# A change to a kernel

A Trainium2 kernel in Tile. Each change is traced through the code before it is run; then its result is given, and at the end why.

## The inputs

From the reference program:

~~~python
D_MODEL = 1024
BATCH = 1
SEQ = 512
DEPTH = 1
CHUNK = 64
N_HEADS_A = 4
HEAD_DIM_A = 64
WIDTH_A = N_HEADS_A * 2 * HEAD_DIM_A
Q_BLOCK = 128
N_HEADS_B = 8
HEAD_DIM_B = 64
WIDTH_B = N_HEADS_B * HEAD_DIM_B
N_PREV_CHUNKS = 8
REL_CLIP = 128
IN_COLS = 3 * WIDTH_A + 3 * WIDTH_B + 2 * D_MODEL
N_EXPERTS = 32
TOP_K = 4
D_FF = 1024
SWIGLU_ALPHA = 1.702
SWIGLU_LIMIT = 7.0
EXPERT_BLOCK = 128
DEEPNORM_ALPHA = (2 * DEPTH) ** 0.25
DEEPNORM_BETA = (8 * DEPTH) ** -0.25
LN_EPS = 1e-5
HEAD_DIM = D_MODEL // 16
NSA_HEADS = 6
NSA_KV_GROUPS = 2
NSA_HPG = NSA_HEADS // NSA_KV_GROUPS
CMP_BLOCK = 32
CMP_STRIDE = 16
CMP_HIDDEN = 2 * HEAD_DIM
SLC_BLOCK = 64
SLC_TOPN = 16
WINDOW = 512
NSA_QBLOCK = 64
FORCE_BONUS = 1000.0
NEG_BIG = -1e30
LB_FLOOR = 1e-30
SB_HEADS = 4
SB_QBLOCK = 128
HG_HEADS = 6
HG_KDIM = HEAD_DIM
HG_VDIM = HEAD_DIM
HG_CHUNK = 64
NUM_BUCKETS = 32
MAX_DISTANCE = 128
D_NSA = NSA_HEADS * HEAD_DIM
D_KV = NSA_KV_GROUPS * HEAD_DIM
D_SB = SB_HEADS * HEAD_DIM
def setup_inputs(seed=0):
    out = dict(first_inputs(seed))
    for name, value in second_inputs(seed + 1).items():
        if name != "x":
            out[name + "_2"] = value
    return out
def setup_inputs(seed=0):
    import zlib
    import numpy as np
    out = dict(_drawn_inputs(seed))
    spreads = {}
    factors = {'b_gate': 8.0,
     'lambda_q1': 24.477,
     'lambda_k1': 3.869,
     'lambda_q2': 4.906,
     'lambda_k2': 6.718,
     'subln_w': 5.452,
     'rel_bias': 8.0,
     'w_branch_b': 3.459,
     'b_router': 8.0,
     'b_exp_in': 8.0,
     'b_exp_out': 8.0,
     'cmp_pos_2': 8.0,
     'w_ck1_2': 5.547,
     'w_ck2_2': 5.529,
     'hg_norm_w_2': 5.943,
     'rel_bias_2': 5.089,
     'ln_b_2': 2.667}
    for name, (base, spread) in spreads.items():
        noise = np.random.default_rng([zlib.crc32(name.encode()), seed]).standard_normal(out[name].shape)
        drawn = base * np.exp(spread * noise) if base else spread * noise
        out[name] = jnp.asarray(drawn.astype(out[name].dtype))
    for name, factor in factors.items():
        out[name] = (out[name] * factor).astype(out[name].dtype)
    return out
~~~

## The kernel

This version passes the check below. Parts that the changes do not touch are left out, as marked.

~~~python
from contextlib import ExitStack, contextmanager
import numpy as np
import concourse.bacc as bacc
import concourse.bass as bass
import concourse.mybir as mybir
import concourse.tile as tile
from concourse._compat import with_exitstack
from concourse.bass_utils import run_bass_kernel_spmd
F32 = mybir.dt.float32
FR = mybir.dt.float32r
BF = mybir.dt.bfloat16
I32 = mybir.dt.int32
U32 = mybir.dt.uint32
AF = mybir.ActivationFunctionType
OP = mybir.AluOpType
AX = mybir.AxisListType
NEG = -1.0e30
ALPHA = 2.0 ** 0.25
NS, NH = 17, 10
LL = 4, 3
CE = 24
LP = 1
SM = 4
XO = "g0123"
MA, ME, MP, MV = 8, 14, 24, 34
HO, HI = 6, 3
W2 = 25
L2 = 1, 1
WC = 3
PV = (0,)
QT = "S"
MB = 0
SE = 12
PG = ()
FI = -1
RP = 1
HP = 50
F1, F2, F3 = "svpbqc", "h", "z"
WS, WN, WZ = 34, 78, 50
ZO = 3, 0, 1, 4, 2
FL, FS = 9, 3
RQ, LQ, S2 = 0, 0, 1
PO = ()
HK = ()
NL = "aAzZxyvw"
CH = "zZ"
# ... lines 47 to 53 stand in the diff
RL, RS = 3, 2
def mix_in(main, fill, nm, nf):
    i = j = 0
    for _ in main:
        i += 1
        while j * nm < i * nf:
            j += 1
            if next(fill, 1):
                break
    for _ in fill:
        pass
def weave(*gs):
    gs = [[0.0, 1.0 / n, g] for g, n in gs]
    while gs:
        x = min(gs, key=lambda x: x[0])
        x[0] += x[1]
        if next(x[2], 1):
            gs.remove(x)
        else:
            yield
class K:
    def __init__(self, tc, ctx, a, out, dbg):
        self.tc, self.nc, self.a, self.out, self.dbg = tc, tc.nc, a, out, dbg
        E = ctx.enter_context
        self.const = E(tc.tile_pool(name="const", bufs=1))
        self.S = E(tc.tile_pool(name="S", bufs=NS))
        self.W = E(tc.tile_pool(name="W", bufs=2))
        self.P = E(tc.tile_pool(name="P", bufs=2, space=bass.MemoryType.PSUM))
        self.D = E(tc.tile_pool(name="D", bufs=1, space=bass.MemoryType.DRAM))
        self.n = self.nsc = 0
        self.ws_init()
    def uid(self, s):
        self.n += 1
        return f"{s}_{self.n}"
    def slot(self, shape, dt=FR, name="s", tag=None):
        small = tag == "H" if tag else int(np.prod(shape[1:])) <= 1024
        return self.S.tile(shape, dt, name=self.uid(name), tag="H" if small else "S", bufs=NH if small else NS)
    def ps(self, shape, tag, bufs):
        return self.P.tile(shape, F32, name=self.uid(tag), tag=tag, bufs=bufs)
    def mm(self, shape=(128, 512)):
        return self.ps(list(shape), "mm", 4)
    def tp(self, shape=(128, 4, 128)):
        return self.ps(list(shape), "tp", 2)
    def sc(self, shape=(128, 512)):
        return self.ps(list(shape), "sc", 2)
    def scm(self):
        self.nsc += 1
        return self.mm() if SM and self.nsc % SM == 0 else self.sc()
    def w(self, shape, dt, tag, bufs=2):
        return self.W.tile(shape, dt, name=self.uid(tag), tag=tag, bufs=bufs)
    def mm3(self, out, l, r, start, stop, **kw):
        (lh, ll), (rh, rl) = l, r
        mm = self.nc.tensor.matmul
        mm(out, lh, rh, start=start, stop=False, **kw)
        mm(out, lh, rl, start=False, stop=False, **kw)
        return mm(out, ll, rh, start=False, stop=stop, **kw)
    def mm3s(self, ops, start, stop):
        for x, y in ((0, 0), (0, 1), (1, 0)):
            for out, l, r in ops:
                self.nc.tensor.matmul(out, l[x], r[y], start=start and x == y, stop=stop and x == 1)
    def split(self, src, hi, lo, scale=1.0, eng=None):
        nc = self.nc
        h = nc.scalar.activation(hi, src, AF.Copy, scale=scale)
        if scale == 1.0:
            l = (eng or nc.vector).tensor_tensor(lo, src, f(hi), op=OP.subtract)
        else:
            l = nc.vector.scalar_tensor_tensor(lo, src, scale, f(hi), op0=OP.mult, op1=OP.subtract)
        return h, l
    @contextmanager
    def behind(self, *ins):
        here = self.nc.cur_bb.bb.instructions
        with ExitStack() as st:
            for i in ins:
                if i is not None and any(x is i.ins for x in here):
                    st.enter_context(self.tc.issue_after(i.ins))
            yield
    def ws_init(self):
        self.plan, self.raws, self.ready = [], [], []
        self.ws_ld = self.ws_sp = self.ws_used = 0
        self.last_hi = self.last_lo = None
# ... lines 134 to 148 left out
    def ws_pump(self, nl, ns):
# ... lines 150 to 158 left out
        while self.ws_sp < min(ns, self.ws_ld):
# ... lines 160 to 167 left out
            self.last_hi, self.last_lo = self.split(raw, hi, lo, eng=self.nc.gpsimd if self.ws_sp - self.moe_at in PO else None)
# ... lines 169 to 202 left out
    def ln(self, x, g, b, out, kind, pool=1):
# ... lines 204 to 221 left out
        for i, sl in enumerate(sls):
            nc.scalar.activation(out[:, sl], x[:, sl], AF.Identity, scale=r[:, 1:2], bias=r[:, 2:3])
# ... lines 224 to 232 left out
    def block1(self):
# ... lines 234 to 331 left out
        def attn_a(u):
            qk, vt = units.pop(u), vts.pop(u)
            slope = 2.0 ** (-8.0 * (u + 1) / 4)
            bias = self.w([128, 512], F32, "bias", 3)
            nc.gpsimd.tensor_scalar(bias, self.dist, slope, None, op0=OP.mult)
            nc.gpsimd.memset(bias[0:64, 448:512], -NEG)
            o = self.mm()
            aT = self.slot([128, 4, 512], F32, "aT")
            vc = slice((u % 2) * 128, (u % 2) * 128 + 128)
            def finish(i, p0):
                self.pT(p0, i, aT[:, i, :])
                yield
                self.pv(o, i, lambda kt: vt[:, kt, vc], aT[:, i, :])
            last = None
            for i in range(4):
                kl = (i + 1) * 128
                (p0, s0), (p1, s1) = scores(qk, i, (bias, bias))
# ... lines 349 to 364 left out
            nc.scalar.activation(sq, ss, AF.Sqrt, scale=1.0 / 128, bias=self.eps)
# ... lines 366 to 369 left out
        def attn_b(j):
# ... lines 371 to 373 left out
            for s in range(2):
                hd = 2 * j + s
                bias = self.w([128, 512], F32, "bias", 3)
                nc.gpsimd.tensor_copy(bias[:, 0:256], nrb0[:, hd:hd + 1].to_broadcast([128, 256]))
                nc.scalar.dma_start(bias[:, 256:512], bass.AP(tensor=rbd.tensor, offset=rbd.offset + 384 * hd + 127,
                                                              ap=[[8 * 384 - 1, 128], [1, 256]]))
                nc.gpsimd.memset(bias[0:64, 448:512], -NEG)
                biases.append(bias)
            aTs = [self.slot([128, 4, 512], F32, "aT") for _ in range(2)]
# ... lines 383 to 406 left out
        def gate(n):
# ... lines 408 to 413 left out
            nc.scalar.activation(gts[jj][:, t, x, :], ps, AF.Tanh, scale=0.5, bias=hbg[:, j:j + 1])
# ... lines 415 to 508 left out
        self.look_l, self.look_s = OL, OS
# ... lines 510 to 513 left out
        h1d = self.D.tile([512, 1024], F32, name="h1d")
        self.h1d = h1d
        self.accd = self.D.tile([512, 1024], F32, name="accd")
        h1s, self.x0 = [], None
        self.oh0 = self.w([128, 4, 128], F32, "bias", 3)
        def sink(i, h1):
# ... lines 520 to 522 left out
            nc.scalar.dma_start(h1d[tk, :], h1)
# ... lines 524 to 526 left out
            if i == 3:
                with self.behind(self.last_mm):
# ... lines 529 to 604 left out
    def oh4(self, ixf):
        oh = self.w([128, 4, 32], F32, "oh4", 1)
        self.nc.vector.tensor_tensor(oh, self.iota32[:, None, :].to_broadcast([128, 4, 32]),
                                     ixf[:, :, None].to_broadcast([128, 4, 32]), op=OP.is_equal)
        return oh
# ... lines 610 to 617 left out
    def route(self, i):
# ... lines 619 to 626 left out
        ix = self.w([128, 8], U32, "ix")
        nc.vector.max_index(out=ix, in_max=mx, in_values=lg)
        ixf = self.ixf[:, i, :]
        nc.vector.tensor_copy(ixf, ix[:, 0:4])
        oh = self.oh4(ixf)
        sel = self.selb[:, i, :]
        with nc.allow_low_precision("ones and zeros"):
            nc.vector.tensor_reduce(out=sel, in_=oh.rearrange("p j e -> p e j"), axis=AX.X, op=OP.add)
# ... lines 635 to 650 left out
    def gates_of(self):
        nc, mx, ixf = self.nc, self.mx, self.ixf
        TT = nc.vector.tensor_tensor
        g4 = self.w([128, 4, 4], F32, "g4", 1)
        TT(g4, mx[:, :, 0:4], mx[:, :, 0:1].to_broadcast([128, 4, 4]), op=OP.subtract)
        nc.scalar.activation(g4, g4, AF.Exp)
        sm = self.w([128, 4], F32, "gsm", 1)
        nc.vector.tensor_reduce(out=sm, in_=g4, axis=AX.X, op=OP.add)
        nc.vector.reciprocal(sm, sm)
        TT(g4, g4, sm[:, :, None].to_broadcast([128, 4, 4]), op=OP.mult)
        p = self.w([128, 512], F32, "p", 4)
        oh = p.rearrange("p (i j e) -> p i j e", i=4, j=4)
        TT(oh, self.iota32[:, None, None, :].to_broadcast([128, 4, 4, 32]),
           ixf[:, :, :, None].to_broadcast([128, 4, 4, 32]), op=OP.is_equal)
        TT(oh, oh, g4[:, :, :, None].to_broadcast([128, 4, 4, 32]), op=OP.mult)
        nc.vector.tensor_reduce(out=self.G, in_=oh.rearrange("p i j e -> p i e j"), axis=AX.X, op=OP.add)
        self.split3(self.G, self.V[:, :, :, 2:5], p[:, 0:128].rearrange("p (i e) -> p i e", i=4))
# ... lines 668 to 685 left out
    def moe_xg(self):
        xg = self.slot([128, 2, 1024], F32, "xg")
        self.xg = [xg[:, i, :] for i in range(2)]
        for x in self.xg:
# ... lines 690 to 714 left out
    def ohT(self, e):
        nc, oh, tp = self.nc, self.onehot(e), self.tp()
        for i in range(4):
            nc.tensor.matmul(tp[:, i, :], oh[:, i, :], self.identb, start=True, stop=True)
# ... lines 719 to 721 left out
    def parts(self, e):
        return [self.V[:, i, e, :] for i in range(4)]
    def onehot(self, e, tag="oh"):
        oh = self.w([128, 4, 128], BF, tag, 3 if tag == "bias" else 1)
        self.last_oh = self.nc.vector.tensor_tensor(oh, self.iota1[:, None, :].to_broadcast([128, 4, 128]),
                                     self.posm[:, :, e:e + 1].to_broadcast([128, 4, 128]), op=OP.is_equal)
        return oh
    def index_mm(self, e, oh):
        ps = self.tp()
        for i in range(4):
            self.nc.tensor.matmul(ps[:, 0, :5], oh[:, i, :], self.V[:, i, e, :], start=i == 0, stop=i == 3)
        return ps
    def index_of(self, ps):
# ... lines 735 to 737 left out
        ix = self.w([128, 1], I32, "sx", 6)
        nc.vector.tensor_scalar(ix, sc[:, 1:2], self.pbig, None, op0=OP.add)
        return ix.bitcast(U32), sc[:, 4:5]
    def slots_of(self, oh, V):
        nc = self.nc
        ps = self.tp()
        for i in range(4):
            nc.tensor.matmul(ps[:, 0, :2], oh[:, i, :], V[i][:, 0:2], start=i == 0, stop=i == 3)
        ixf = self.w([128, 1], F32, "sxf")
        nc.vector.tensor_reduce(out=ixf, in_=ps[:, 0, 0:2], axis=AX.X, op=OP.add)
        ix = self.w([128, 1], I32, "sx", 6)
        nc.vector.tensor_scalar(ix, ixf, self.pbig, None, op0=OP.add)
        return ix.bitcast(U32)
    def gates_at(self, oh, V):
        nc = self.nc
        ps = self.tp()
        for i in range(4):
            nc.tensor.matmul(ps[:, 0, :3], oh[:, i, :], V[i][:, 2:5], start=i == 0, stop=i == 3)
# ... lines 756 to 758 left out
    def moe_gather(self, dst, src, ix):
        self.nc.gpsimd.indirect_dma_start(out=dst, out_offset=None, in_=src[:, :],
                                          in_offset=bass.IndirectOffsetOnAxis(ap=ix[:, 0:1], axis=0),
                                          bounds_check=511, oob_is_err=False)
        return dst
    def moe_sums(self, ix):
        y = self.slot([128, 1024], F32, "h4")
        return self.moe_gather(y, self.accd, ix)
    def t128(self, src, scale=1.0):
        xT = [self.slot([128, 8, 128], FR, "xT") for _ in range(2)]
        for _ in self.t128_in(xT, src, scale):
            pass
        return xT
    def t128_in(self, xT, src, scale=1.0, pairs=False):
        nc = self.nc
        for g in range(2):
            tp = self.tp()
            for k in range(4):
                c0 = k // 2 * 256 + k % 2
                nc.tensor.transpose(tp[:, k, :], src[g][:, c0:c0 + 255:2] if pairs else src[g][:, k * 128:(k + 1) * 128],
                                    self.ident)
            ks = slice(4 * g, 4 * g + 4)
            self.split(tp, xT[0][:, ks, :], xT[1][:, ks, :], scale)
            yield
    def moe_h(self, xT, ones, brow, get, hb=None, beside=None):
        nc = self.nc
        hb = hb or [self.mm() for _ in range(4)]
        for n in range(4):
            nc.tensor.matmul(hb[n], ones, brow[:, n * 512:(n + 1) * 512], start=True, stop=False)
        k = n = 0
        while k < 8:
            wh, wl = get()
            for c in range(0, wh.shape[1], 512):
                at = self.mm3(hb[n], (xT[0][:, k, :], xT[1][:, k, :]), (wh[:, c:c + 512], wl[:, c:c + 512]), False, k == 7)
                k, n = k + n // 3, (n + 1) % 4
                if beside and n == 0 and k < 8:
                    with self.tc.issue_after(at.ins):
                        next(beside, 0)
        for _ in beside or ():
            pass
        return hb
    def swiglu(self, hb):
        nc = self.nc
        r = []
        for n in range(2):
            t = self.w([128, 512], F32, "s", 2)
            u = self.w([128, 512], F32, "p", 4)
            with self.behind(self.last_hi):
                nc.scalar.activation(t, hb[n], AF.Tanh, scale=0.851)
                nc.scalar.activation(u, hb[2 + n], AF.Identity, bias=1.0)
            nc.vector.scalar_tensor_tensor(t, t, 1.0, hb[n], op0=OP.add, op1=OP.mult)
            nc.vector.tensor_scalar(u, u, 8.0, -6.0, op0=OP.min, op1=OP.max)
            nc.vector.scalar_tensor_tensor(u, t, GMAX, u, op0=OP.min, op1=OP.mult)
            r.append(u)
        return r
    def moe_y(self, aT, get, bank=None):
        yb = [(bank or self.sc)() for _ in range(2)]
        k = n = 0
        while k < 8:
            wh, wl = get()
            if len(wh.shape) == 3:
                wh, wl = (x.rearrange("p k c -> p (k c)") for x in (wh, wl))
            for c in range(0, wh.shape[1], 512):
                self.mm3(yb[n], (aT[0][:, k, :], aT[1][:, k, :]), (wh[:, c:c + 512], wl[:, c:c + 512]), k == 0, k == 7)
                k, n = k + n, 1 - n
        return yb
    def y_out(self, yb, y, ix, g):
        nc = self.nc
        with self.behind(self.last_lo):
            for n in range(2):
                ysl = y[:, n * 512:n * 512 + 512]
                nc.vector.scalar_tensor_tensor(ysl, yb[n], g, ysl, op0=OP.mult, op1=OP.add)
        nc.gpsimd.indirect_dma_start(out=self.accd[:, :], out_offset=bass.IndirectOffsetOnAxis(ap=ix[:, 0:1], axis=0),
                                     in_=y, in_offset=None, bounds_check=511, oob_is_err=False)
    def count(self):
        nc, c = self.nc, self.const
        pc = self.sc()
        for i in range(4):
            nc.tensor.matmul(pc[:, :32], self.onesb, self.selb[:, i, :], start=i == 0, stop=i == 3)
        self.xb = xb = c.tile([128, 32], F32, name="xb")
        nc.vector.tensor_scalar(xb, pc[:, :32], 128.0, None, op0=OP.is_gt)
        for n in (256.0, 384.0):
            nc.vector.scalar_tensor_tensor(xb, pc[:, :32], n, xb, op0=OP.is_gt, op1=OP.add)
        self.nx = c.tile([128, 2], F32, name="nx")
        nc.vector.tensor_reduce(out=self.nx[:, 0:1], in_=xb, axis=AX.X, op=OP.add)
# ... lines 844 to 853 stand in the diff
                cum, le, oe = t[:, 32:64], t[:, 64:96], t[:, 96:128]
                nc.vector.tensor_copy(jf, self.iota32[:, bass.ds(j, 1)])
                nc.vector.tensor_tensor_scan(cum, self.xb, self.iota32[:, 0:1].to_broadcast([128, 32]), 0.0, op0=OP.add, op1=OP.add)
                nc.vector.tensor_scalar(le, cum, jf, None, op0=OP.is_le)
                nc.vector.tensor_reduce(out=ef, in_=le, axis=AX.X, op=OP.add)
                nc.vector.tensor_tensor(le, le, self.xb, op=OP.mult)
                nc.vector.tensor_reduce(out=bf, in_=le, axis=AX.X, op=OP.add)
                nc.vector.tensor_tensor(bf, jf, bf, op=OP.subtract)
                nc.vector.tensor_scalar(bf, bf, 1.0, 128.0, op0=OP.add, op1=OP.mult)
                ei = self.w([128, 1], I32, "ovi", 1)
                nc.vector.tensor_copy(ei, ef)
                er = nc.sync.value_load(ei[0:1, 0:1], min_val=0, max_val=31)
                nc.vector.tensor_scalar(oe, self.iota32, ef, None, op0=OP.is_equal)
                pr = t[:, 128:256].rearrange("p (i e) -> p i e", i=4)
                pos = t[:, 4:8]
                oeb = oe[:, None, :].to_broadcast([128, 4, 32])
                nc.vector.tensor_tensor(pr, self.posm, oeb, op=OP.mult)
                nc.vector.tensor_reduce(out=pos, in_=pr, axis=AX.X, op=OP.add)
                nc.vector.tensor_scalar(pos, pos, bf, None, op0=OP.subtract)
                oh = self.w([128, 4, 128], BF, "oh", 1)
                nc.vector.tensor_tensor(oh, self.iota1[:, None, :].to_broadcast([128, 4, 128]),
                                        pos[:, :, None].to_broadcast([128, 4, 128]), op=OP.is_equal)
                V = self.w([128, 4, 5], BF, "ovV", 1)
                nc.vector.tensor_copy(V, self.V[:, :, 0, :])
                nc.vector.tensor_scalar(V[:, :, 0], pos, -1.0, self.pidx1, op0=OP.mult, op1=OP.add)
                nc.vector.tensor_tensor(pr, self.G, oeb, op=OP.mult)
                nc.vector.tensor_reduce(out=t[:, 12:16], in_=pr, axis=AX.X, op=OP.add)
# ... lines 881 to 887 stand in the diff
                e64 = self.w([64, 2], FR, "ove", 1)
                nc.vector.tensor_scalar(e64[:, 0:1], ecol[:64, :], ef[:64, :], None, op0=OP.is_equal)
                w1 = a["w_exp_in"][bass.ds(er, 1)].rearrange("o (k p) c -> p (o k) c", p=128)
                w2 = a["w_exp_out"][bass.ds(er, 1)].rearrange("o (k p) c -> p (o k) c", p=128)
                it = iter([w[:, k, c:c + 512] for w in (w1, w2) for k in range(8) for c in range(0, w.shape[2], 512)])
                def get():
                    raw, hi, lo = self.w([128, 512], F32, "bias", 3), self.w([128, 512], FR, "p", 4), self.w([128, 512], FR, "p", 4)
                    nc.sync.dma_start(raw, next(it))
                    self.split(raw, hi, lo)
                    return hi, lo
                hb = self.moe_h(xT, e64[:, 0:1].to_broadcast([64, 128]), self.bin[:64, :], get)
                aT = self.t128(self.swiglu(hb), 0.5)
                y = self.moe_sums(ix)
                self.y_out(self.moe_y(aT, get), y, ix, g)
    def moe(self):
        nc = self.nc
        self.look_l, self.look_s = LL
        self.ws_cap = self.moe_end
        if MB == 1:
            self.moe_bias()
        ix, xg, xT, gs, sums = {}, {}, {}, {}, None
        ohs = [None] * 3
        with self.behind(self.last_oh0):
            ohs[1] = self.onehot(1, "bias")
        with self.behind(self.last_oh0, self.last_oh):
# ... lines 913 to 922 stand in the diff
        def y_parts(e):
            yb = self.moe_y(aT, self.ws_get)
            yt, g = self.slot([128, 2, 1024], FR, "yt"), gs.pop(e)
            for n in range(2):
                nsl = slice(512 * n, 512 * n + 512)
                self.split(yb[n], yt[:, 0, nsl], yt[:, 1, nsl], g)
            return yt
        def gates():
            with self.behind(self.last_lo):
                self.gates_of()
        def beside(e):
            nonlocal aT
            if e == 0:
                with self.behind(self.last_lo):
                    ohs[0] = self.onehot(0, "bias")
                    ohs[2] = self.onehot(2, "bias")
                yield
                ix[0] = self.slots_of(ohs[0], self.parts(0))
                yield
                ix[2] = self.slots_of(ohs[2], self.parts(2))
                xg[2] = self.moe_gather(self.xg[0], self.h1d, ix[2])
                yield
                gates()
                yield
                yield
            elif r is not None:
                aT = [self.slot([128, 8, 128], FR, "xT") for _ in range(2)]
                yield from self.t128_in(aT, r, 0.5, True)
            if e < 31:
                x = xg.pop(e + 1)
                xT[e + 1] = [self.slot([128, 8, 128], FR, "xT") for _ in range(2)]
                yield from self.t128_in(xT[e + 1], [x[:, :512], x[:, 512:]])
            if 0 < e < 30:
                ps = self.index_mm(e + 2, oh)
                yield
                with self.behind(self.last_lo):
                    ix[e + 2], gs[e + 2] = self.index_of(ps)
                    xg[e + 2] = self.moe_gather(self.xg[e % 2], self.h1d, ix[e + 2])
            if e == 1:
                yield
# ... lines 963 to 979 stand in the diff
                self.look_s = LE
                self.acc_load()
                oT = [self.ohT(x) for x in (30, 31)]
                gT, b3 = self.out_bias()
            hb = self.moe_h(xT.pop(e), self.e64[:, e:e + 1].to_broadcast([128, 128]), self.bin, self.ws_get,
                            [x() for x in (self.sc, self.mm) * 2] if e == 1 else None, beside(e))
            r = self.swiglu(hb)
            if 0 < e < 31:
# ... lines 988 to 994 stand in the diff
                r = None
        self.ws_cap = self.moe_end + WC
        yt.append(y_parts(31))
        def last(i):
            ts = slice(128 * i, 128 * i + 128)
            for n in range(2):
                nsl = slice(512 * n, 512 * n + 512)
                ps = self.mm()
                nc.tensor.matmul(ps, gT[:, ts], b3[:, nsl], start=True, stop=False)
                for o, t in zip(oT, yt):
                    for x in range(2):
                        nc.tensor.matmul(ps, o[:, ts], t[:, x, nsl], start=False, stop=t is yt[1] and x == 1)
                av = self.acc[i // 2][:, i % 2, nsl]
                nc.vector.tensor_tensor(av, av, ps, op=OP.add)
        self.moe_last = last
    def softmax_exp(self, sc, kl, bias):
        nc = self.nc
        s = self.w([128, 512], F32, "s", 2)
        mn = self.w([128, 1], F32, "mn", 4)
        nc.vector.tensor_tensor_reduce(s[:, :kl], sc[:, :kl], bias, op0=OP.add, op1=OP.min, scale=1.0, scalar=3e38,
                                       accum_out=mn)
        p = self.w([128, 512], F32, "p", 4)
        sm = self.w([128, 1], F32, "sm", 6)
        nc.scalar.activation(p[:, :kl], s[:, :kl], AF.Exp, scale=-1.0, bias=mn, accum_out=sm)
        return p, sm
    def pT(self, p, i, aT):
        tp = self.tp()
        for kt in range(i + 1):
            self.nc.tensor.transpose(tp[:, kt, :], p[:, kt * 128:(kt + 1) * 128], self.ident)
        kl = 128 * i + 128
        self.nc.scalar.copy(aT[:, :kl], tp.rearrange("p k t -> p (k t)")[:, :kl])
    def pv(self, o, i, v, aT, start=True, stop=True):
        for kt in range(i + 1):
            self.nc.tensor.matmul(o[:, i * 128:(i + 1) * 128], v(kt), aT[:, kt * 128:(kt + 1) * 128],
                                  start=start and kt == 0, stop=stop and kt == i)
    def pv2(self, o, i, v, aT, start=True, stop=True):
        for kt in range(i + 1):
            for s in range(2):
                self.nc.tensor.matmul(o[64 * s:64 * s + 64, i * 128:(i + 1) * 128], v(s, kt), aT(s)[:, kt * 128:(kt + 1) * 128],
                                      start=start and kt == 0, stop=stop and kt == i)
    def block2_plan(self):
        w, a = self.a["w_in_2"], self.a
        c0 = 0
        for n in [512] + [128] * 10 + [256, 128, 18] + [128] * 7 + ["w_ck1_2", "w_cv1_2"] + [128] * 8:
            if isinstance(n, str):
                for x in range(2):
                    self.ws_add([128, 8, 128], (lambda r: r, a[n][1024 * x:1024 * x + 1024].rearrange("(k p) c -> p k c", p=128)),
                                joint=True)
            else:
                if n == 512:
                    self.ws_wide(w, c0)
                else:
                    self.ws_cols(w, c0, n)
                c0 += n
        for n in range(2):
            self.ws_wide(a["w_out_2"], n * 512)
    def block2_load(self):
        nc, c, a = self.nc, self.const, self.a
        cs = self.slot([128, 512], F32, "cst")
        nc.gpsimd.dma_start(cs, a["cst"][:, 0:512])
        lb = c.tile([128, 6, 3], F32, name="lb")
        nc.gpsimd.dma_start(lb[:, 0, :], a["hg_lb_2"])
        self.hnw = c.tile([128, 3], F32, name="hnw")
        nc.gpsimd.dma_start(self.hnw, a["hg_norm_w_2"])
        return cs, lb
    def block2_consts(self, cs, lb):
        nc, c, a = self.nc, self.const, self.a
        self.tmask = c.tile([128, 6, 64], mybir.dt.uint8, name="tmask")
        nc.vector.tensor_copy(self.tmask.rearrange("p a b -> p (a b)"), cs[:, :384])
        self.triI = c.tile([128, 128], F32, name="triI")
        nc.vector.tensor_copy(self.triI, cs[:, 384:512])
        tt, ts = nc.vector.tensor_tensor, nc.vector.tensor_scalar
        tt(lb[:, 1, :], lb[:, 0, :], lb[:, 0, :], op=OP.subtract)
        nc.scalar.activation(lb[:, 1, :], lb[:, 1, :], AF.Exp)
        nc.vector.reciprocal(lb[:, 2, :], lb[:, 1, :])
        tt(lb[:, 1, :], lb[:, 1, :], lb[:, 2, :], op=OP.mult)
        tt(lb[:, 1, :], lb[:, 1, :], lb[:, 1, :], op=OP.subtract)
        ts(lb[:, 2, :], lb[:, 1, :], 1e-30, None, op0=OP.max)
        ts(lb[:, 4, :], lb[:, 1, :], -1.0, 1.0, op0=OP.mult, op1=OP.add)
        nc.scalar.activation(lb[:, 5, :], lb[:, 4, :], AF.Ln)
        self.lb = lb
# ... lines 1076 to 1102 left out
    def block2(self):
# ... lines 1104 to 1299 left out
        def hgrn_in(j):
# ... lines 1301 to 1303 left out
            ACT(key, key, AF.Ln, bias=1.0)
            STT(key, f_, 0.0, key, op0=OP.min, op1=OP.subtract)
            ACT(lf, key, AF.Exp)
            ACT(lf, lf, AF.Ln, scale=lb[:, 4, j:j + 1], bias=lb[:, 2, j:j + 1])
            TT(key, key, f_, op=OP.subtract)
            ACT(key, key, AF.Exp, bias=lb[:, 5, j:j + 1])
# ... lines 1310 to 1362 left out
        def hgrn_out(j):
# ... lines 1364 to 1372 left out
            D = self.w([128, 4], F32, "hD")
# ... lines 1374 to 1419 left out
        def stick():
# ... lines 1421 to 1425 left out
            for j in range(2):
# ... lines 1427 to 1440 left out
                for l, z_ in zip(lr, z):
                    ACT(l, l, AF.Ln, bias=1.0)
# ... lines 1443 to 1474 left out
        def nsa():
# ... lines 1476 to 1499 left out
            for j in range(3):
                biases = []
                for s in range(2):
                    h = 3 * s + j
                    bias = self.w([128, 512], F32, "bias", 3)
                    nc.gpsimd.tensor_copy(bias[:, 0:256], self.t5f[:, h:h + 1].to_broadcast([128, 256]))
                    d = self.t5d
                    nc.sync.dma_start(bias[:, 256:512], bass.AP(tensor=d.tensor, offset=d.offset + 384 * h + 127,
                                                                ap=[[6 * 384 - 1, 128], [1, 256]]))
                    biases.append(bias)
# ... lines 1510 to 1517 left out
                def finish(i, br, ps):
                    aT = self.slot([128, 2, 512], F32, "aT")
                    for s, p0 in enumerate(ps):
                        self.pT(p0, i, aT[:, s, :])
                    yield
                    self.pv2(o, i, lambda s, kt: T["v"][:, br, kt, 64 * s:64 * s + 64], lambda s: aT[:, s, :],
# ... lines 1524 to 1555 left out
        def bias():
# ... lines 1557 to 1563 left out
        parts = {"s": P_stick, "v": P_v, "p": P_blocks, "c": P_compress, "q": P_nq, "b": bias, "h": P_zh, "z": P_z}
        fill = chain(P_fq(1), P_fq(2), *[parts[x]() for x in F1])
        mix_in(hgrn(), fill, 72, HF)
        st, ns = stick(), nsa()
        for _ in weave((chain(*[parts[x]() for x in F2]), W2), (some(st, SE), max(SE, 1))):
            pass
        for _ in weave((st, WS), (ns, WN), (chain(*[parts[x]() for x in F3]), WZ)):
# ... lines 1571 to 1585 left out
    def out_proj(self, mTh, mTl, res, hs, gn, bn, sink, kind, look=(OL2, OS2)):
# ... lines 1587 to 1683 left out
~~~

## The check

Each version is built for the chip and then run in the instruction-level simulator with its race detector on. The run must end, and the outputs must be finite and agree with the reference within bounds. A version can fail by a data race, a semaphore race, a deadlock, NaN or inf, wrong values, a read of memory that it has not written, or a refusal by the build. The simulator fills memory that was never written with NaN and refuses most reads of bytes that still belong to an earlier tile. Tile gives a tile its slot at its first write; tiles of one tag take their slots in the order in which the code first writes them, while other ready work may be reordered; a deadlock over slots is found when the kernel is built. The race detector takes semaphore waits and drains, with what follows from them, as order. Queue order serves between TensorE's matmuls and transposes, except in the row-tile case below; on another engine it does not order a compute instruction's write after an earlier compute instruction's read, whatever the distance. It also counts as data races, when nothing orders them, two engines on one PSUM bank and 32-partition quadrant, reads included; two matmuls from different row tiles of one tiling mode into one bank and quadrant; and two Pool instructions in which different Q7 cores both read or both write the same 16 partitions, the cores being counted from each operand's start partition. A wait on an engine's compute instruction covers its earlier compute instructions. Most reads of SBUF or PSUM bytes last written under another tensor's name are refused, padding included.

## Change 1, to the kernel above

~~~diff
--- before.py
+++ after.py
@@ -47,7 +47,7 @@
 LE = 1
 HF = 160
 GX = 10
-OL, OS, OL2, OS2, OE = 1, 1, 6, 0, 20
+OL, OS, OL2, OS2, OE = 1, 1, 6, 0, 0
 GMAX = 7.0 * (1.0 + float(np.tanh(7.0 * 0.851)))
 def f(ap):
     return ap.bitcast(F32)
@@ -844,10 +844,11 @@
         nxi = c.tile([128, 2], I32, name="nxi")
         nc.vector.tensor_copy(nxi[:, 0:1], self.nx[:, 0:1])
         self.nxi = nxi
-    def overflow(self, free):
+    def overflow(self):
         nc, a = self.nc, self.a
         n = nc.values_load(self.nxi[0:1, 0:1], min_val=0, max_val=16)
         with self.tc.If(n > 0):
+            self.gates_of()
             with self.tc.For_i(0, n, 1) as j:
                 t = self.slot([128, 256], F32, "ovf")
                 jf, ef, bf, ecol = (t[:, x:x + 1] for x in range(4))
@@ -881,7 +882,7 @@
                 self.split3(t[:, 12:16], V[:, :, 2:5], t[:, 16:20])
                 ix = self.slots_of(oh, [V[:, i, :] for i in range(4)])
                 g = self.gates_at(oh, [V[:, i, :] for i in range(4)])
-                x = self.moe_gather(self.xg[free], self.h1d, ix)
+                x = self.moe_gather(self.xg[0], self.h1d, ix)
                 xT = self.t128([x[:, :512], x[:, 512:]])
                 nc.vector.tensor_scalar(ecol, self.pidx, 32.0, -32.0, op0=OP.is_ge, op1=OP.mult)
                 nc.vector.tensor_tensor(ecol, ecol, self.pidx, op=OP.add)
@@ -913,10 +914,12 @@
             self.ws_pump(self.ws_used + FL, self.ws_used + FS)
         xT[0] = [self.slot([128, 8, 128], FR, "xT") for _ in range(2)]
         with self.behind(self.last_x0, self.last_oh):
+            self.count()
             for g in range(2):
                 _, lo = self.split(self.x0[g], *(x[:, 4 * g:4 * g + 4, :] for x in xT[0]))
             ix[1] = self.slots_of(ohs[1], self.parts(1))
             xg[1] = self.moe_gather(self.xg[1], self.h1d, ix[1])
+        self.overflow()
         aT = r = None
         def y(e):
             self.y_out(self.moe_y(aT, self.ws_get, self.mm if e == 0 else None), sums, ix.pop(e), gs.pop(e))
@@ -963,17 +966,14 @@
                 for x in range(3):
                     gs[x] = self.gates_at(ohs[x], self.parts(x))
         for e in range(32):
-            if e == OE:
-                self.overflow(e % 2)
             if 0 < e < 30:
                 with self.behind(self.last_lo):
                     oh = self.onehot(e + 2)
-            if e == CE:
-                b2 = self.block2_load()
-            if e == CE + 2:
-                self.block2_consts(*b2)
-            if e == 1:
-                self.count()
+            with self.behind(self.last_lo):
+                if e == CE:
+                    b2 = self.block2_load()
+                if e == CE + 4:
+                    self.block2_consts(*b2)
             if 0 < e < 31:
                 sums = self.moe_sums(ix[e - 1])
             if e == 31:
@@ -988,7 +988,7 @@
                 y(e - 1)
             if e == 31:
                 yt = [y_parts(30)]
-            if e in (OE - 1, 31):
+            if e == 31:
                 aT = [self.slot([128, 8, 128], FR, "xT") for _ in range(2)]
                 for _ in self.t128_in(aT, r, 0.5, True):
                     pass
~~~

### Trace

1. The hunks in order.
 - `OE` goes from 20 to 0.
 - `overflow(self, free)` becomes `overflow(self)`, with `self.gates_of()` first inside the `If`. This touches `self.G`, `self.V[..., 2:5]` and the tags `g4`, `gsm`, `p`.
 - The gather target `self.xg[free]` becomes `self.xg[0]`.
 - `self.count()` moves in front of the split of `x0` (one `sc` bank; const tiles `xb`, `nx`, `nxi`), and `self.overflow()` follows the gather of expert 1.
 - The loop loses the `OE` call and the `e == 1` count. `block2_load` and `block2_consts` go under `behind(self.last_lo)`, and the constants move from e = 26 to e = 28.
 - The early transpose at `OE - 1` goes; only e = 31 keeps it.

2. `OE`: could a remaining use give it meaning at 0? The diff removes `if e == OE` and `e in (OE - 1, 31)`. The printed lines hold no other use.

3. Gates: overflow now runs before `beside(0)` calls `gates()`. Who writes `G` and `V[..., 2:5]` before `nc.vector.tensor_copy(V, self.V[:, :, 0, :])` and `tensor_tensor(pr, self.G, oeb, ...)`? The new `gates_of()` writes `out=self.G` and splits it into `self.V[:, :, :, 2:5]`, inside the same `If` and in front of the `For_i`. Each path that reads these bytes has written them.

4. Does the second `gates_of` in `beside(0)` damage the first? It reads `mx`, `ixf` and `iota32`, and no printed line of it writes those. `g4` is a new tile each time, and `G` and `V` get the same values again. With n = 0 the first call is skipped and the second is the first real write, ahead of `gates_at` at e = 1 and `index_mm` at e = 1. Both paths end with valid gates. `self.G` may first be written inside the conditional, but the later call rewrites all of it outside before any outside read.

5. Columns 0 and 1 of `V`: expert 1's `slots_of` reads `V[i][:, 0:2]` before the `If`, so these are written earlier. Overflow copies all five columns and then overwrites columns 0 and 2 to 4 of its own `V`. Column 1 comes from that earlier write. `posm` is already read by `onehot(1, "bias")`.

6. Trip count: `values_load(self.nxi[0:1, 0:1])` now follows `count()`, with only the splits of `x0`, expert 1's `slots_of` and its gather between. `count` reads `self.selb[:, i, :]` for four blocks. `route(i)` writes `sel` there, and `posm` is already in use by this point. The lines that build `posm` are left out. `nxi` column 0 is written from `nx[:, 0:1]`, and Tile makes the semaphore for the load.

7. PSUM: `count` takes one `sc` bank in front of the split that empties `x0`. Could it wait for ever if `x0` holds both `sc` banks? The tag of `x0` is in lines left out. The splits write `xT[0]` and need nothing from `pc`. A waiting `pc` matmul leaves them ready, other ready work may be reordered, and they free the banks. `behind` adds edges only from the `x0` matmul and the one-hot to later work, so no edge leads from `pc` to the splits. There is no cycle.

8. Banks in the overflow body: `moe_h` takes four `mm`, `moe_y` two `sc`, and the transposes, `slots_of` and `gates_at` take `tp`. Before the loop, `x0` has been consumed by the splits and `hb` of e = 0 does not exist. The counts 4, 2 and 2 suffice.

9. Tag `bias`, three slots. `ohs[1]` stays live across the whole overflow, since `gates_at(ohs[x], ...)` reads it at e = 1. `self.oh0` holds another until its last use. `get()` takes `raw` from the same tag. With `oh0` finished after `x0`, two slots remain and `raw` needs one at a time. Even one would do: each `raw` is released after its split. `ohs[0]` and `ohs[2]` are first written in `beside(0)`, after the loop, when the `raw` tiles are gone: 1 + 2 = 3.

10. Tag `p`, four slots. `gates_of` uses one and ends. Each `get` uses `hi` and `lo`, and `swiglu` holds two `u` until `t128` reads them; no `get` for `moe_y` is traced before that. The old place had to transpose `r` first because its two `p` were live there. Here `aT = r = None`, so the removed block has nothing to save. `oh` has one buffer; no outer `oh` is live, because the first `onehot(e + 2)` comes at e = 1.

11. Tag `H`, ten slots. Overflow uses `ovf` 1, `xT` 2, `aT` 2 and `y` 1, six in all. Outside, `xT[0]` holds 2, so 8. At the old place `xT[20]` and `aT` held 4, so 10. Other holders from block 1 are in lines left out, but `x0` is already made at this point. The count is lower than before.

12. `xg[0]`: is anything in it yet? Expert 0 comes through `x0`, expert 1 is in `self.xg[1]`, and expert 2 goes to `self.xg[0]` only in `beside(0)`. Both halves belong to one tile, and the halves are disjoint. Rows out of bounds keep old contents, so the half needs an earlier fill; the body of `for x in self.xg:` in `moe_xg` is left out. The later gather for expert 2 needs that same fill. The write after the overflow's transposes is ordered by Tile.

13. `accd`: overflow reads it through `moe_sums` and scatters back, now before expert 0. The moved read needs initial contents. The first regular read is at e = 1, and neither e = 0 nor `beside(0)` prints any write of `accd`, so the initial write belongs to left-out code before. Addition order over experts does not matter. Within the loop, trip j + 1 follows trip j through the back edge, a full barrier with a drain. The Trainium skill's DMA page warns that a DMA reading what another wrote needs its semaphore; Tile tracks `accd` and supplies it.

14. Other operands: `self.bin` and `pidx` are read earlier than at e = 20. `bin` is needed by `moe_h` at e = 0, directly afterwards, and no printed loop line writes it. `MB` is 0, so its load stands in front of `moe`. No new operand gives Pool a PSUM access: the gather and scatter use SBUF and DRAM, and `count` reads `pc` on VectorE.

15. Basic blocks: after the `If`, old `last_lo` or `last_hi` may lie in another block. `behind` tests `any(x is i.ins for x in here)` and skips them, inside the loop body too. `issue_after(at.ins)` in `moe_h` uses a matmul of the current block, and overflow passes no `beside`.

16. Removed transpose at e = 19: `r` now survives to `beside(20)`, where `elif r is not None` allocates `aT` and transposes with 0.5, as in every other trip. `y(19)` at e = 20 uses that `aT`. At e = 31 the kept block does the last one and sets `r = None`.

17. Constants at e = 28: `cst` is [128, 512], so tag `H`, and is held from e = 24 to 28. A trip needs `xT[e]` 2, `sums` 1, `aT` 2 and `xT[e+1]` 2, in all 7, plus `cst` 8 of 10. `block2_consts` is traced at the head of trip 28 and waits only on DMA and an earlier split. `lb` and `hnw` are const tiles, loaded before use. Nothing in the experts reads `triI`, `tmask` or `lb`.

18. Weighing: no step leaves a fault. The riskiest new accesses are overflow's reads of `G` and `V[..., 2:5]` ahead of the regular gates, closed by `self.gates_of()` inside the `If`. The next is the `bias` tag, closed by one `raw` at a time beside `ohs[1]`. What stays unseen is the first writes of `accd` and `xg`, which later printed reads need in any case. The forecast is a pass.

Verdict before the run: it passes the check (chance of passing: 79 in 100).

### Result

The version deadlocked.

~~~text
DeadlockException: Deadlock detected!
Tile hS_3109_15386 (needed by I-15387, InstMemset from kernel.py::1383) is waiting for a slot of tag 'hS' of pool 'W' (bufs=2); all of that tag's slots are held by hS_3011_14663, hS_3053_15039.
Tile bias_852_3980 (needed by I-3870, BassTileConditionalBlock from kernel.py::850) is waiting for a slot of tag 'bias' of pool 'W' (bufs=3); only 1 of that tag's slots is held (by bias_818_3811), but this control-flow block can't start until as many are free as its body uses.
Tile whi_1021_4508 (needed by I-4510, InstActivation from kernel.py::116) is waiting for a slot of tag 'S' of pool 'S' (bufs=17); all of that tag's slots are held by bin_735_3293, raw_1020_4506, raw_819_3813, raw_820_3815, raw_821_3817, raw_822_3819, whi_1011_4461, whi_1015_4481, whi_759_3447, whi_762_3453, whi_823_3821, wlo_1012_4462, wlo_1016_4482, wlo_760_3448, wlo_763_3454, wlo_824_3822, xg_734_3290.
If the tiles on a line above must be live at the same time, raise bufs= for their tag or give some of them another tag.
  line 1681, in kernel: nc = build(arrs)
  line 1676, in build: with tile.TileContext(nc) as tc:
~~~

## Trying a fix

The second line of the message names the conditional block. It needs a slot of tag `bias` (bufs=3), finds only `bias_818_3811` held, and cannot start until as many slots are free as its body uses. Each `get()` in `overflow` makes a `raw` of that tag, often enough to use all three. The holder is `ohs[1]`, written before the block and read again by `gates_at(ohs[x], ...)` after it. Moving `self.overflow()` between them closed the cycle; step 9 counted simultaneous uses, not the block's entry demand. The `S` and `hS` lines are likely work stalled behind the block. A repair must end the first one-hot before the block. Rebuilding it afterwards from `posm` does so; computing its gates earlier would need `gates_of` outside the `If`.

~~~diff
--- before.py
+++ after.py
@@ -921,4 +921,5 @@
             xg[1] = self.moe_gather(self.xg[1], self.h1d, ix[1])
         self.overflow()
+        ohs[1] = self.onehot(1, "bias")
         aT = r = None
         def y(e):
~~~

The old one-hot is last read by `slots_of` before the block, so all three `bias` slots can become free. Afterwards the rebuilt tile and `ohs[0]`, `ohs[2]` fill exactly three. The values are the same, since no printed line writes `posm` in between. The body's six `H` tiles beside `xT[0]` make eight of ten. The main risk is another tag or PSUM bank held across the block, or the first write of `self.G` inside the conditional; neither shows in the message. Chance of passing: 80 in 100.

The patched version passed the check.

The run confirms that ending the one-hot before the block and rebuilding it afterwards is enough; the patched version was not run on a chip. It does not show how the block's demand is counted. The patch cures the fault at the price of a second one-hot on VectorE. "A repair must end the first one-hot before the block" is too strong: a separate tag for `raw` or the one-hot would also separate them. The message gives only the tile name `bias_818_3811`; that it is `ohs[1]` is borne out by the patch, which ends only that tile before the block.

## Why change 1 failed

The deciding rule comes from the message, and an `If` being scheduled as one discrete unit agrees with it: the slots that a conditional block uses for tiles first written in it must be free before it starts. Before the change, overflow ran at e = 20, long after the `gates_at` of e = 1, so no one-hot of tag `bias` spanned the block.

On a chip. The build stops while the instructions are being ordered, so no program exists and nothing reaches a chip.

The trace in hindsight. Step 9 went wrong. It recorded that "`ohs[1]` stays live across the whole overflow", then concluded "Even one would do: each `raw` is released after its split." That assumes the body's tiles compete for slots one by one, as outside a conditional. Counting the 48 `raw` writes (8·4 for `w1`, 8·2 for `w2`) against three slots, and asking whether `gates_at` could run before the block, would have shown the cycle.

Step 10 passed over a clue: the removed `OE - 1` transpose let the two `u` of tag `p` be released before the block. Step 18 repeats step 9's closure and is false with it. The sum of six `H` tiles in step 11, with two held by `xT[0]`, gives eight of ten and stands. Steps 3 and 4, on the gates inside the `If`, hold as well.

To carry over. When an `If` block, or a tile used around it, is added or moved, list for each tag its body uses the tiles written before it and last read after it, and require the body's full slot demand, not its momentary need, to be free beside them.
